# A change to a kernel

A Trainium2 kernel in raw Bass. Each change is traced through the code before it is run; then its result is given, and at the end why.

## The inputs

From the reference program:

~~~python
D_MODEL = 1024
BATCH = 1
SEQ = 128
DEPTH = 1
DEC_BATCH = 1
DEC_SEQ = 1024
PAST_LEN = 256
GRID_W = 64
EPS = 1e-6
HG_HEADS = 4
HG_DK = 128
HG_DV = 128
HG_KW = HG_HEADS * HG_DK
HG_VW = HG_HEADS * HG_DV
HG_CHUNK = 32
LRU_W = D_MODEL // 2
LRU_BLOCKS = 8
LRU_BW = LRU_W // LRU_BLOCKS
CONV_W = 4
LRU_C = 8.0
PK_HEADS = 8
N_KEYS = 128
N_EXPERTS = N_KEYS * N_KEYS
PK_TOPK = 16
PK_DQ = 256
PK_DH = PK_DQ // 2
PK_TOKEN_BLOCK = 128
IN_SIZES = (HG_KW, HG_KW, HG_KW, HG_VW, HG_VW, LRU_W, LRU_W, D_MODEL, D_MODEL)
IN_W = sum(IN_SIZES)
IN_SPLITS = tuple(sum(IN_SIZES[:i + 1]) for i in range(len(IN_SIZES) - 1))
kernel_name = 'hybrid_hgrn2_rglru_peer_diffusion_step'
_drawn_inputs = setup_inputs
def setup_inputs(seed: int = 0) -> dict:
    key = jax.random.key(seed)
    ks = jax.random.split(key, 32)
    D = D_MODEL
    def nrm(k, shape, s):
        return jax.random.normal(k, shape, jnp.float32) * s
    a_c = jax.random.uniform(ks[18], (DEPTH, 2, LRU_W), jnp.float32, 0.9, 0.999)
    sig = a_c ** (1.0 / LRU_C)
    lru_lambda = jnp.log(sig) - jnp.log1p(-sig)
    return {
        'x_prompt': nrm(ks[0], (BATCH, SEQ, D), 1.0),
        'x_sample': nrm(ks[1], (DEC_BATCH, DEC_SEQ, D), 1.0),
        'state_hgrn': nrm(ks[2], (DEC_BATCH, DEPTH, 2, HG_HEADS, HG_DK, HG_DV), 0.5),
        'state_rglru': nrm(ks[3], (DEC_BATCH, DEPTH, 2, LRU_W), 0.5),
        'c': nrm(ks[4], (DEC_BATCH, D), 1.0),
        'c_ctx': nrm(ks[5], (D,), 1.0),
        'w_mod': nrm(ks[6], (DEPTH, D, 6 * D), 0.5 * D ** -0.5),
        'b_mod': nrm(ks[7], (DEPTH, 6 * D), 0.01),
        'norm1': 1.0 + nrm(ks[8], (DEPTH, D), 0.02),
        'w_in': nrm(ks[9], (DEPTH, D, IN_W), D ** -0.5),
        'hg_lb_logits': nrm(ks[10], (2, DEPTH + 1, HG_KW), 0.5),
        'hg_norm': 1.0 + nrm(ks[11], (DEPTH, HG_DV), 0.02),
        'lru_conv_w': nrm(ks[12], (DEPTH, CONV_W, LRU_W), CONV_W ** -0.5),
        'lru_conv_b': nrm(ks[13], (DEPTH, LRU_W), 0.01),
        'lru_w_r': nrm(ks[14], (DEPTH, 2, LRU_BLOCKS, LRU_BW, LRU_BW), LRU_BW ** -0.5),
        'lru_b_r': nrm(ks[15], (DEPTH, 2, LRU_W), 0.01),
        'lru_w_i': nrm(ks[16], (DEPTH, 2, LRU_BLOCKS, LRU_BW, LRU_BW), LRU_BW ** -0.5),
        'lru_b_i': nrm(ks[17], (DEPTH, 2, LRU_W), 0.01),
        'lru_lambda': lru_lambda,
        'w_branch_a': nrm(ks[19], (DEPTH, HG_VW, D), HG_VW ** -0.5),
        'w_branch_b': nrm(ks[20], (DEPTH, LRU_W, D), LRU_W ** -0.5),
        'w_out': nrm(ks[21], (DEPTH, D, D), D ** -0.5),
        'norm2': 1.0 + nrm(ks[22], (DEPTH, D), 0.02),
        'pk_w_q': nrm(ks[23], (DEPTH, D, PK_HEADS * PK_DQ), D ** -0.5),
        'pk_sub_keys': nrm(ks[24], (DEPTH, 2, PK_HEADS, N_KEYS, PK_DH), PK_DH ** -0.5),
        'pk_u': nrm(ks[25], (DEPTH, N_EXPERTS, D), D ** -0.5),
        'pk_v': nrm(ks[26], (DEPTH, N_EXPERTS, D), PK_HEADS ** -0.5),
        'norm_f': 1.0 + nrm(ks[27], (D,), 0.02),
    }
def setup_inputs(seed=0):
    import zlib
    import numpy as np
    out = dict(_drawn_inputs(seed))
    spreads = {}
    factors = {'state_hgrn': 25.897,
     'state_rglru': 3.644,
     'norm1': 3.446,
     'hg_norm': 8.0,
     'lru_b_r': 41.112,
     'lru_b_i': 31.492,
     'norm2': 23.061,
     'norm_f': 9.453,
     'lru_conv_b': 4.316}
    for name, (base, spread) in spreads.items():
        noise = np.random.default_rng([zlib.crc32(name.encode()), seed]).standard_normal(out[name].shape)
        drawn = base * np.exp(spread * noise) if base else spread * noise
        out[name] = __import__('jax').numpy.asarray(drawn.astype(out[name].dtype))
    for name, factor in factors.items():
        out[name] = (out[name] * factor).astype(out[name].dtype)
    return out
~~~

## The kernel

This version passes the check below. Parts that the changes do not touch are left out, as marked.

~~~python
from contextlib import ExitStack
import numpy as np
import concourse.bass as bass
from concourse import mybir
ALU = mybir.AluOpType
ACT = mybir.ActivationFunctionType
F32 = mybir.dt.float32
I32 = mybir.dt.int32
U32 = mybir.dt.uint32
AX_X = mybir.AxisListType.X
P = 128
D = 1024
KD = D // P
N_CTX = 128
N_LAT = 1024
T = N_CTX + N_LAT
TILES = T // P
NCH = 3
CH = T // NCH
GRID_W = 64
# ... lines 21 to 23 left out
CHUNK = 32
# ... lines 25 to 29 left out
PK_HEADS = 8
TOPK = 16
NKEYS = 128
NEG = -3.0e38
RING = 8
ROUNDS = PK_HEADS * TOPK // RING
PAIRS = PK_HEADS // 2
RPP = ROUNDS // PAIRS
DVE_HEAD = 33
GRP = 2
# ... lines 40 to 45 left out
TI = 2 * TILES
# ... lines 47 to 70 left out
A_B = A_RING + RING * 2 * D
assert A_KEY + 16 * P <= A_RING and A_WO + KD * D <= A_END and A_X + 6 * D <= A_SIG
assert A_B >= A_WM - 8
def wait_alone(eng, sem, value):
    eng.wait_ge(sem, value)
    eng.nop(nofuse=True)
class Chain:
    def __init__(self, eng, sem, base=0):
        self.eng, self.sem, self.base, self.n = eng, sem, base, 0
    def __call__(self, ins, alone=False):
        self.n += 1
        ins.then_inc(self.sem, 1)
        if alone:
            wait_alone(self.eng, self.sem, self.base + self.n)
        else:
            self.eng.wait_ge(self.sem, self.base + self.n)
def build(nc, xT, x_tok, cT, w_mod, b_mod, n1T, w_in, par, wri, s0, w_mg, w_out, n2, nf, w_q, keys,
          uv, y_out, hg_out, lru_out, mod_d, x1_d):
    ctx = ExitStack()
    sb = lambda name, shape, dt=F32: nc.alloc_sbuf_tensor(name, shape, dt)
    sem = lambda name: nc.alloc_semaphore(name)
    AR = sb("arena", [P, A_END])
    ident = sb("ident", [P, P])
# ... lines 94 to 106 left out
    PS = nc.alloc_psum_tensor("ps", [P, 8, 512], F32)
# ... lines 108 to 110 left out
    W = AR[:, A_W:A_BUF].rearrange("p (b k c) -> p b k c", b=NB, k=KD)
    buf = lambda n: AR[:, A_BUF + n * T:A_BUF + (n + 1) * T]
    Q, SG, K, CUM = buf(0), [buf(1), buf(2)], [buf(3), buf(4)], buf(5)
    QD, KI, KE = [buf(6), buf(7)], [buf(8), buf(9)], [buf(10), buf(11)]
    V, XC, R, I = buf(12), buf(13), [buf(14), buf(15)], [buf(16), AR[:, A_BUF + 17 * T + 0:A_BUF + 17 * T + 0 + T]]
    XR = AR[:, A_BUF + 17 * T:A_BUF + 17 * T + XR_W]
    S = AR[:, A_S:A_ATT].rearrange("p (n v) -> p n v", n=NS)
    ATT = AR[:, A_ATT:A_KET].rearrange("p (d n t) -> p d n t", d=2, n=2)
    KET = AR[:, A_KET:A_SM].rearrange("p (n j k) -> p n j k", n=2, j=CPT)
    SM = AR[:, A_SM:A_WRI]
# ... lines 121 to 123 left out
    WMOD = AR[:, A_BUF:A_BUF + 2 * 4096].rearrange("p (n k c) -> p n k c", n=2, k=KD)
    MROW = AR[0:2, A_BUF + 8192:A_BUF + 8192 + MODW]
    BROW = AR[0:2, A_BUF + 8192 + MODW:A_BUF + 8192 + 2 * MODW]
    SQ = [AR[:, A_W + n * T:A_W + (n + 1) * T] for n in range(2)]
    RS = AR[:, A_W + 2 * T:A_W + 3 * T]
    Vt = V.rearrange("p (t v) -> p t v", t=TILES)
# ... lines 130 to 158 left out
    def tile_of(it):
        return it if it < TILES else TI - 1 - it
    count, reads, writes = 0, {}, {}
    slot = 0
    for it in range(TI):
        d, tt = it // TILES, tile_of(it)
        first_ctx, first_lat = tt == 0, tt == (1 if d == 0 else TILES - 1)
        for jj in range(CPT):
# ... lines 167 to 171 left out
            last_lat = jj == CPT - 1 and tt == (TILES - 1 if d == 0 else 1)
# ... lines 173 to 183 left out
    LAST_CTX = max(k for _, k, final in writes.values() if final)
    state_of = lambda it, jj: reads[it, jj]
    MG = AR[:, A_MG:A_WM].rearrange("p (k t) -> p k t", k=KD)
    WMG = [AR[:, A_WM + n * WM:A_WM + (n + 1) * WM].rearrange("p (b c) -> p b c", c=P) for n in range(2)]
    SIG = [[AR[:, A_SIG + (2 * n + g) * CH:A_SIG + (2 * n + g + 1) * CH] for g in range(2)] for n in range(2)]
# ... lines 189 to 198 left out
    RG = AR[:, A_RING:A_B].rearrange("p (s c) -> p s c", s=RING)
    bt = lambda n: AR[:, A_B + n * D:A_B + (n + 1) * D]
    XN, XE, H2N, H2C, H2T_, W2B, SH2B, G2B, NFB, _, QQ, DG_, Y, SC_, CD_, OH_ = [bt(n) for n in range(16)]
    assert A_B + 16 * D <= A_END
    H2T = H2T_.rearrange("p (k t) -> p k t", k=KD)
    QS, QTS = QQ[:, 0:512], QQ[:, 512:1024]
    DG = DG_.rearrange("p (s c) -> p s c", s=RING)
    SCS, SCW = SC_[:, 0:512], SC_[:, 512:1024]
    CAND, CANDW = CD_[:, 0:512], CD_[:, 512:1024]
    OH = [OH_[:, 0:512], OH_[:, 512:1024]]
    small = [A_B + 9 * D]
    def sm(*shape, dt=F32):
# ... lines 211 to 213 left out
        assert small[0] <= A_B + 10 * D
# ... lines 215 to 219 left out
    EIDX, GATE = sm(2 * P, dt=U32), sm(2 * P)
    IDXS = sm(2, RING, dt=U32)
    iota = sm(TOPK)
    SV, SI, SIF = sm(4, TOPK), sm(4, TOPK, dt=U32), sm(4, TOPK)
    BEST, POS = sm(2, TOPK), sm(2, TOPK, dt=U32)
    PRE, GEL, COEF, st = sm(RING), sm(RING), sm(RING), sm(8)
    PHL = sb("places", [P, 2, 2, TOPK], U32)[:]
    PHF, EE = sb("places_f", [P, 2, 2, TOPK])[:], sb("key_numbers", [P, 2, 2, TOPK])[:]
    l_wq, l_rows, l_rows2, l_g2, l_nf = sem("l_wq"), sem("l_rows"), sem("l_rows_lat"), sem("l_g2"), sem("l_nf")
    l_xn, l_xe = sem("l_xn"), sem("l_xe")
    n_sq, n_sd, h2_r, h2t_r, h2t_e = sem("n_square"), sem("n_sd"), sem("h2_ready"), sem("h2T_ready"), sem("h2T_evac")
    q_r, q_e, qt_r, qt_e, sc_r, sc_e = (sem(x) for x in ("q_ready", "q_evac", "qT_ready", "qT_evac",
                                                         "scores_ready", "scores_evac"))
    top_r, ge_r = sem("top_ready"), sem("gate_exp_ready")
    c_pair, c_front, c_end = sem("pair_step"), sem("front_step"), sem("end_step")
    pair_done, idx_r = sem("pair_done"), sem("round_index_ready")
    gathered = [sem(f"gathered{n}") for n in range(RING)]
    dots, gel_r, coef_r, diag_r, v_used = (sem(x) for x in ("dots", "gelu_ready", "coef_ready", "diag_ready",
# ... lines 238 to 244 stand in the diff
        for n in range(2):
            sp.dma_start(WMG[n], w_mg[n]).then_inc(l_wm[n], 16)
        sp.dma_start(WO, w_out).then_inc(l_wo, 16)
        with sp.Fori(0, KD // 2 - 1) as i:
            for u in range(2):
                sp.wait_ge(mg_ready, i * 2 * NCH + (u + 1) * NCH)
                sp.dma_start(WMG[u], w_mg[2 * i + 2 + u]).then_inc(l_wm[u], 16)
        sp.wait_ge(mg_free, NMG)
        sp.wait_ge(md_out, 16)
        for s in range(2):
            sp.dma_start(XT[4 + s], row(mod_d[s, 2 * D:3 * D])).then_inc(l_g1, 16)
# ... lines 256 to 259 left out
        sp.dma_start(KEYS, keys).then_inc(l_wq, 16)
        for t in range(TILES):
            sp.wait_ge(x1_r, t + 1)
            sp.dma_start(x1_d[t], XT[2 + t % 2]).then_inc(x1_st[t % 2], 16)
            if t + 2 < TILES:
                sp.dma_start(XT[t % 2], x_tok[t + 2]).then_inc(l_xt[t % 2], 16)
        sp.wait_ge(x1_st[0], 16 * ((TILES + 1) // 2))
        sp.wait_ge(x1_st[1], 16 * (TILES // 2))
        sp.dma_start(XN, x1_d[0]).then_inc(l_xn, 16)
        sp.dma_start(XE, x1_d[0]).then_inc(l_xe, 16)
        sp.dma_start(W2B, row(mod_d[0, 4 * D:5 * D])).then_inc(l_rows, 16)
        sp.dma_start(Y, row(n2)).then_inc(l_rows, 16)
        sp.dma_start(SH2B, row(mod_d[0, 3 * D:4 * D])).then_inc(l_rows, 16)
        sp.dma_start(G2B, row(mod_d[0, 5 * D:6 * D])).then_inc(l_g2, 16)
        sp.dma_start(NFB, row(nf)).then_inc(l_nf, 16)
        sp.wait_ge(h2_r, 1)
        sp.dma_start(W2B, row(mod_d[1, 4 * D:5 * D])).then_inc(l_rows2, 16)
        sp.dma_start(SH2B, row(mod_d[1, 3 * D:4 * D])).then_inc(l_rows2, 16)
        sp.dma_start(XN, x1_d[1]).then_inc(l_xn, 16)
        def tile(t, last):
            if not last:
                sp.wait_ge(h2_r, t + 2)
                sp.dma_start(XN, x1_d[t + 2]).then_inc(l_xn, 16)
            sp.wait_ge(y_r, t + 1)
            sp.dma_start(y_out[t], Y).then_inc(y_st, 16)
            sp.dma_start(XE, x1_d[t + 1]).then_inc(l_xe, 16)
        tile(0, False)
        sp.dma_start(G2B, row(mod_d[1, 5 * D:6 * D])).then_inc(l_g2, 16)
        with sp.Fori(1, TILES - 2) as t:
            tile(t, False)
        tile(TILES - 2, True)
        sp.wait_ge(y_r, TILES)
        sp.dma_start(y_out[TILES - 1], Y).then_inc(y_st, 16)
        sp.wait_ge(y_st, 16 * TILES)
        sp.wait_ge(st_out, 48 * HEADS)
    def stage_b_pool(pool):
        pool.wait_ge(x1_r, TILES)
        nc.gpsimd.iota(iota, pattern=[[1, TOPK]], base=0, channel_multiplier=0,
                       allow_small_or_imprecise_dtypes=True).then_inc(it_r, 1)
        def fetch(r, par_, first=False):
            pool.wait_ge(idx_r, r + 1)
            for s in range(RING):
                if not first:
                    wait_alone(pool, v_used, r * RING + (s + 1 - RING))
                nc.gpsimd.indirect_dma_start(
                    out=RG[:, s, :], out_offset=None, in_=uv,
                    in_offset=bass.IndirectOffsetOnAxis(ap=IDXS[:, par_, s:s + 1], axis=0),
                ).then_inc(gathered[s], 16)
        fetch(0, 0, first=True)
        fetch(1, 1)
        with pool.Fori(0, (TILES * ROUNDS - 2) // 2) as i:
            fetch(i * 2 + 2, 0)
            fetch(i * 2 + 3, 1)
    def stage_b_pe(pe):
        with pe.Fori(0, KD // 2) as i:
            for u in range(2):
                pe.wait_ge(l_wm[u], i * 16 + 16)
                for n in range(NCH):
                    b = 4 * ((u * NCH + n) % 2)
                    sl = slice(n * CH, (n + 1) * CH)
                    for g, (src, w0, nk) in enumerate(((hT, 0, KD), (hT, KD, KD), (oA, 2 * KD, HEADS),
                                                       (hB, 2 * KD + HEADS, HEADS))):
                        for k in range(nk):
                            mm = nc.tensor.matmul(PS[:, b + g, 0:CH], WMG[u][:, w0 + k, :], src[:, k, sl],
                                                  start=(k == 0), stop=(k == nk - 1))
                    mm.then_inc(mg_ready, 1)
# ... lines 326 to 329 left out
        for t in range(TILES):
            if t >= 2:
                pe.wait_ge(mix_f, t - 1)
            for n in range(2):
                for k in range(KD):
                    mm = nc.tensor.matmul(PS[:, 2 * (t % 2) + n, :], MG[:, k, t * P:(t + 1) * P],
                                          WO[:, k, n * 512:(n + 1) * 512], start=(k == 0), stop=(k == KD - 1))
            mm.then_inc(mix_r, 1)
        pe.wait_ge(mix_f, TILES)
        pe.wait_ge(l_wq, 80)
        def front(tn):
            pe.wait_ge(h2_r, tn + 1)
            for k in range(KD):
# ... lines 343 to 365 stand in the diff
                    pe.wait_ge(diag_r, n0)
                    for n in range(2):
# ... lines 368 to 398 stand in the diff
            for u in range(2):
                for n in range(NCH):
                    c = u * NCH + n
                    act.wait_ge(mg_ready, i * 2 * NCH + c + 1)
# ... lines 403 to 465 stand in the diff
        with dve.Fori(0, KD // 2) as i:
            for u in range(2):
                for n in range(NCH):
                    c = u * NCH + n
                    dve.wait_ge(mg_sig, i * 2 * NCH + c + 1)
                    for g in range(2):
                        ins = v.tensor_tensor(SIG[c % 2][g], PS[:, 4 * (c % 2) + 2 + g, 0:CH], SIG[c % 2][g],
                                              ALU.mult)
                    ins.then_inc(mg_ch, 1)
                    dve.wait_ge(mg_ch, i * 2 * NCH + c + 1)
                    v.tensor_tensor(MG[:, i * 2 + u, n * CH:(n + 1) * CH], SIG[c % 2][0], SIG[c % 2][1],
                                    ALU.add).then_inc(mg_free, 1)
        dve.wait_ge(l_g1, 32)
        for t in range(TILES):
# ... lines 480 to 484 left out
            v.tensor_tensor(o, PS[:, 2 * (t % 2):2 * (t % 2) + 2, :].rearrange("p b c -> p (b c)"), g1,
                            ALU.mult).then_inc(mix_f, 1)
            dve.wait_ge(mix_f, t + 1)
            dve.wait_ge(l_xt[t % 2], 16 * (t // 2 + 1))
            v.tensor_tensor(o, o, XT[t % 2], ALU.add).then_inc(x1_r, 1)
        def front(tn, rows):
            ch = Chain(dve, c_front, tn * FRONT_STEPS)
            dve.wait_ge(n_sd, tn + 1)
            rows()
            ch(v.reciprocal(st[:, 4:5], st[:, 1:2]))
# ... lines 495 to 559 stand in the diff
            sl = slice(g * GRP, (g + 1) * GRP)
# ... lines 561 to 633 stand in the diff
    def _(sp):
        sp.dma_start(cs[:], cT).then_inc(l_c, 16)
        sp.dma_start(n1[:], n1T).then_inc(l_c, 16)
        for c in range(2):
            sp.dma_start(WMOD[:, c], w_mod[c]).then_inc(l_mw[c], 16)
        sp.dma_start(BROW, b_mod).then_inc(l_b, 16)
        sp.dma_start(hT, xT).then_inc(l_x, 16)
        for c in range(2, MODC):
            sp.wait_ge(m_ready, c - 1)
            sp.dma_start(WMOD[:, c % 2], w_mod[c]).then_inc(l_mw[c % 2], 16)
# ... lines 644 to 648 left out
        def params(h):
            sp.dma_start(pr[:], par[h]).then_inc(l_par, 16)
            for half in range(2):
                a = half * 64
                sp.dma_start(WRI[a:a + 64, :, a:a + 64], wri[h, half]).then_inc(l_par, 16)
# ... lines 654 to 665 left out
        with sp.Fori(0, HEADS - 1) as h:
# ... lines 667 to 675 left out
    def _(pool):
        ch = Chain(pool, s_ms)
        ch(nc.gpsimd.memset(ones[:], 1.0))
        keep = dict(fill=0.0)
        ch(nc.gpsimd.affine_select(out=mask_f[:], in_=ones[:], compare_op=ALU.is_ge, fill=0.0, base=0,
                                   pattern=[[1, P]], channel_multiplier=-1))
        ch(nc.gpsimd.affine_select(out=mask_b[:], in_=ones[:], compare_op=ALU.is_ge, fill=0.0, base=0,
                                   pattern=[[-1, P]], channel_multiplier=1))
        ch(nc.gpsimd.affine_select(out=ident[:], in_=mask_f[:], compare_op=ALU.is_ge, fill=0.0, base=0,
# ... lines 685 to 699 left out
    def _(pe):
        pe.wait_ge(s_silu, 1)
        for c in range(MODC):
# ... lines 703 to 705 left out
            for k in range(KD):
                mm = nc.tensor.matmul(PS[0:2, c % 2, :], cs[:, k, :], WMOD[:, c % 2, k, :],
                                      start=(k == 0), stop=(k == KD - 1))
            mm.then_inc(m_ready, 1)
        pe.wait_ge(s_c, 1)
        pe.wait_ge(m_evac, MODC)
        for n in range(2 * KD):
            mm = nc.tensor.transpose(PS[:, 2, 2 * n:2 * n + 2], MROW[:, n * P:(n + 1) * P], ident[0:2, 0:2])
        mm.then_inc(t_ready, 1)
        for k in range(KD):
            pe.wait_ge(sq_r, k + 1)
            for n in range(NCH):
                mm = nc.tensor.matmul(PS[:, 3 + n, 0:CH], ones[:], SQ[k % 2][:, n * CH:(n + 1) * CH],
                                      start=(k == 0), stop=(k == KD - 1))
            mm.then_inc(ssq_r, 1)
        pe.wait_ge(h_ready, KD)
        with pe.Fori(0, HEADS) as h:
            def z_bank(b, n, rel=False):
# ... lines 724 to 726 left out
                return PS[:, n, 0:CH]
            for b in range(NB):
                pe.wait_ge(l_w[b], h * 16 + 16)
                for n in range(NCH):
                    z = z_bank(b, n)
                    if b == B_V:
                        for u in range(CH // P):
                            t = n * (CH // P) + u
                            for k in range(KD):
                                mm = nc.tensor.matmul(z[:, u * P:(u + 1) * P], hT[:, k, t * P:(t + 1) * P],
                                                      W[:, b, k, :], start=(k == 0), stop=(k == KD - 1))
                    else:
                        for k in range(KD):
                            mm = nc.tensor.matmul(z, W[:, b, k, :], hT[:, k, n * CH:(n + 1) * CH],
                                                  start=(k == 0), stop=(k == KD - 1))
                    mm.then_inc(z_ready, 1)
# ... lines 743 to 749 left out
            def scores(it):
                d, tt = it // TILES, tile_of(it)
                if it % TILES == 0:
                    pe.wait_ge(k_r[d], h + 1)
                sl = slice(tt * P, (tt + 1) * P)
                nc.tensor.transpose(PS[:, 3, 0:P], KE[d][:, sl], ident[:]).then_inc(ket_r, 1)
                if it:
                    pe.wait_ge(att_m, h * TI + it)
                nc.tensor.matmul(PS[:, 4, 0:P], KI[d][:, sl], QD[d][:, sl],
                                 start=True, stop=True).then_inc(att_r, 1)
                pe.wait_ge(ket_e, h * TI + it + 1)
                for j in range(CPT):
                    mm = nc.tensor.matmul(PS[:, 5 + it % 2, j * P:(j + 1) * P], KET[:, it % 2, j, :],
                                          Vt[:, tt, :], start=True, stop=True)
                mm.then_inc(ds_r, 1)
            def outputs(it):
                d, tt = it // TILES, tile_of(it)
# ... lines 767 to 769 left out
                nc.tensor.matmul(PS[:, 7, 0:P], Vt[:, tt, :], ATT[:, d, it % 2, :], start=True, stop=False)
                for jj in range(CPT):
                    j = jj if d == 0 else CPT - 1 - jj
                    st, cnt = state_of(it, jj)
# ... lines 774 to 776 left out
                    mm = nc.tensor.matmul(PS[:, 7, j * CHUNK:(j + 1) * CHUNK], st, QD[d][:, c],
                                          start=False, stop=(jj == CPT - 1))
                mm.then_inc(o_r, 1)
# ... lines 780 to 792 left out
    def _(act):
        A = nc.scalar.activation
        act.wait_ge(l_c, 32)
        A(cs[:], cs[:], ACT.Silu).then_inc(s_silu, 1)
        act.wait_ge(l_x, 16)
        for k in range(KD):
            if k >= 2:
                act.wait_ge(ssq_r, k - 1)
            A(SQ[k % 2], hT[:, k, :], ACT.Square).then_inc(sq_r, 1)
        act.wait_ge(ssq_r, KD)
        act.wait_ge(s_c, 1)
        for n in range(NCH):
            last = A(RS[:, n * CH:(n + 1) * CH], PS[:, 3 + n, 0:CH], ACT.Sqrt, bias=eps[:], scale=1.0 / D)
        last.then_inc(sd_r, 1)
        act.wait_ge(h_ready, KD)
        act.wait_ge(s_c, 2)
        with act.Fori(0, HEADS) as h:
            def evac(b, n, out, func, in_=None, **kw):
                act.wait_ge(z_ready, h * ZC + b * NCH + n + 1)
                return A(out, PS[:, n, 0:CH] if in_ is None else in_, func, **kw)
# ... lines 813 to 816 left out
            A(ps_[:, 8:12], ps_[:, 4:8], ACT.Exp)
            A(ps_[:, 16:18], ps_[:, 14:16], ACT.Exp, scale=-1.0).then_inc(pa[1], 1)
            act.wait_ge(pa[2], h + 1)
            A(ps_[:, 20:22], ps_[:, 18:20], ACT.Ln).then_inc(pa[3], 1)
# ... lines 821 to 823 left out
            A(SG[0], SG[0], ACT.Ln).then_inc(lf_r[0], 1)
            block_out(B_FB, SG[1], ACT.Sigmoid)
            def exps(d):
                act.wait_ge(cum_r[d], h + 1)
                A(QD[d], CUM, ACT.Exp)
                A(KI[d], CUM, ACT.Exp, scale=-1.0)
                e = CHUNK - 1 if d == 0 else 0
                ends = CUM.rearrange("p (c t) -> p c t", t=CHUNK)[:, :, e]
                A(dec[:, d, :], ends, ACT.Exp).then_inc(e_r[d], 1)
                act.wait_ge(tc_r[d], h + 1)
                A(KE[d], KE[d], ACT.Exp).then_inc(e3_r[d], 1)
            act.wait_ge(f_r[1], h + 1)
            A(SG[1], SG[1], ACT.Ln).then_inc(lf_r[1], 1)
# ... lines 837 to 840 left out
            for n in range(NCH):
                lo = N_CTX if n == 0 else 0
                rows = (CH - lo) // GRID_W
                src = PS[:, n, lo:CH].rearrange("p (r c) -> p r c", c=GRID_W)
                evac(B_XR, n, xl[:, r0:r0 + rows, :], ACT.Copy, in_=src).then_inc(z_free, 1)
# ... lines 846 to 855 left out
            for d in range(2):
                A(R[d], R[d], ACT.Tanh, scale=ps_[:, 34 + d:35 + d]).then_inc(s_act, 1)
            act.wait_ge(s_act, h * 2 + 2)
            for d in range(2):
                A((CUM, SG[1])[d], R[d], ACT.Sqrt).then_inc(t2_r[d], 1)
# ... lines 861 to 873 left out
    def _(dve):
        v = nc.vector
        ch = Chain(dve, s_dv)
        dve.wait_ge(l_b, 16)
        for c in range(MODC):
            dve.wait_ge(m_ready, c + 1)
            sl = slice(c * 512, (c + 1) * 512)
            v.tensor_tensor(MROW[:, sl], PS[0:2, c % 2, :], BROW[:, sl], ALU.add).then_inc(m_evac, 1)
# ... lines 882 to 888 left out
        for k in range(KD):
            for s, sl in enumerate((slice(0, N_CTX), slice(N_CTX, T))):
                ins = v.scalar_tensor_tensor(out=hT[:, k, sl], in0=hT[:, k, sl], scalar=w1[:, k, s:s + 1],
# ... lines 892 to 894 left out
            for s, sl in enumerate((slice(0, N_CTX), slice(N_CTX, T))):
                ins = v.tensor_scalar(hT[:, k, sl], hT[:, k, sl], sh1[:, k, s:s + 1], None, ALU.add)
            ins.then_inc(h_ready, 1)
# ... lines 898 to 900 left out
        with dve.Fori(0, HEADS) as h:
# ... lines 902 to 912 left out
            v.tensor_scalar(ps_[:, 18:20], ps_[:, 16:18], 1.0, None, ALU.add).then_inc(pa[2], 1)
# ... lines 914 to 928 left out
            def forget(d):
# ... lines 930 to 932 left out
                v.tensor_scalar(K[d], SG[d], -1.0, 1.0, ALU.mult, ALU.add).then_inc(f_r[d], 1)
# ... lines 934 to 1098 left out
~~~

## The check

Each version is built for the chip and then run in the instruction-level simulator with its race detector on. The run must end, and the outputs must be finite and agree with the reference within bounds. A version can fail by a data race, a semaphore race, a deadlock, NaN or inf, wrong values, a read of memory that it has not written, or a refusal by the build. The simulator fills memory that was never written with NaN and refuses most reads of bytes that still belong to an earlier tile.

## Change 1, to the kernel above

~~~diff
--- before.py
+++ after.py
@@ -238,7 +238,7 @@
                                                             "v_used"))
     acc_free, e_sq, e_sd, y_r, y_st = (sem(x) for x in ("acc_free", "end_square", "end_sd", "y_ready", "y_stored"))
     it_r = sem("iota_ready")
-    PAIR_STEPS, FRONT_STEPS, END_STEPS = 16, 2, 3
+    PAIR_STEPS, FRONT_STEPS, END_STEPS = 16, 2, 2
     def row(ap):
         return ap.partition_broadcast(P)
     def stage_b_sp(sp):
@@ -343,23 +343,33 @@
                 mm = nc.tensor.transpose(PS[:, 2 + k // 4, (k % 4) * P:(k % 4 + 1) * P],
                                          H2N[:, k * P:(k + 1) * P], ident[:])
             mm.then_inc(h2t_r, 1)
-            wait_alone(pe, h2t_e, tn + 1)
-        def pair(tn, i):
-            m = tn * PAIRS + i + 1
-            for k in range(KD):
+        def queries(tn, i, ks):
+            if ks[0] == 0:
+                wait_alone(pe, h2t_e, tn + 1)
+            for k in ks:
                 mm = nc.tensor.matmul(PS[:, 4, :], H2T[:, k, :], WQ[:, k, bass.ds(i * 512, 512)],
                                       start=(k == 0), stop=(k == KD - 1))
-            mm.then_inc(q_r, 1)
-            pe.wait_ge(q_e, m)
+            if ks[-1] == KD - 1:
+                mm.then_inc(q_r, 1)
+        def turn(tn, i):
+            pe.wait_ge(q_e, tn * PAIRS + i + 1)
             for c in range(4):
                 mm = nc.tensor.transpose(PS[:, 5, c * P:(c + 1) * P], QS[:, c * P:(c + 1) * P], ident[:])
             mm.then_inc(qt_r, 1)
-            pe.wait_ge(qt_e, m)
+        def score(tn, i):
+            pe.wait_ge(qt_e, tn * PAIRS + i + 1)
             for c in range(4):
                 mm = nc.tensor.matmul(PS[:, 6, c * P:(c + 1) * P], QTS[:, c * P:(c + 1) * P],
                                       KEYS[:, bass.ds(i * 512 + c * P, P)], start=True, stop=True)
             mm.then_inc(sc_r, 1)
-        def rounds(t, i):
+        def pair(tn, i):
+            queries(tn, i, range(KD))
+            turn(tn, i)
+            score(tn, i)
+        def pair_between(tn, i):
+            return {2: lambda: queries(tn, i, range(4)), 3: lambda: queries(tn, i, range(4, KD)),
+                    4: lambda: turn(tn, i), 5: lambda: score(tn, i)}
+        def rounds(t, i, between):
             for q in range(RPP):
                 for s in range(RING):
                     n0 = (t * ROUNDS + i * RPP + q) * RING + s + 1
@@ -368,31 +378,25 @@
                         mm = nc.tensor.matmul(PS[:, n, :], DG[:, s, :], RG[:, s, D + n * 512:D + (n + 1) * 512],
                                               start=False, stop=False, skip_group_check=True)
                     mm.then_inc(v_used, 1)
-        def clear():
+                    at = (q * RING + s + 1) / GRP - 1
+                    if at in between:
+                        between[at]()
+        def tile(t, first=False, last=False):
+            if not first:
+                pe.wait_ge(acc_free, t)
             for n in range(2):
                 nc.tensor.matmul(PS[:, n, :], zero[:], zero[:, 0:1].to_broadcast([P, 512]),
                                  start=True, stop=False, skip_group_check=True)
-        def tile(t):
-            pe.wait_ge(acc_free, t)
-            clear()
-            front(t + 1)
-            with pe.Fori(0, PAIRS) as i:
-                pair(t + 1, i)
-                rounds(t, i)
+            rounds(t, 0, {} if last else {1: lambda: front(t + 1)} | pair_between(t + 1, 0))
+            with pe.Fori(1, PAIRS) as i:
+                rounds(t, i, {} if last else pair_between(t + 1, i))
         front(0)
         with pe.Fori(0, PAIRS) as i:
             pair(0, i)
-        clear()
-        front(1)
-        with pe.Fori(0, PAIRS) as i:
-            pair(1, i)
-            rounds(0, i)
+        tile(0, first=True)
         with pe.Fori(1, TILES - 1) as t:
             tile(t)
-        pe.wait_ge(acc_free, TILES - 1)
-        clear()
-        with pe.Fori(0, PAIRS) as i:
-            rounds(TILES - 1, i)
+        tile(TILES - 1, last=True)
     def stage_b_act(act):
         A = nc.scalar.activation
         with act.Fori(0, KD // 2) as i:
@@ -403,63 +407,67 @@
                     for g in range(2):
                         ins = A(SIG[c % 2][g], PS[:, 4 * (c % 2) + g, 0:CH], ACT.Sigmoid)
                     ins.then_inc(mg_sig, 1)
-        def front(tn):
+        def row_norm(tn):
             act.wait_ge(l_xn, tn * 16 + 16)
             A(QQ, XN, ACT.Square, accum_out=st[:, 0:1]).then_inc(n_sq, 1)
             act.wait_ge(n_sq, tn + 1)
             A(st[:, 1:2], st[:, 0:1], ACT.Sqrt, bias=eps[:], scale=1.0 / D).then_inc(n_sd, 1)
+        def rows_out(tn):
             act.wait_ge(h2t_r, tn + 1)
             for n in range(2):
                 cp = A(H2T_[:, n * 512:(n + 1) * 512], PS[:, 2 + n, :], ACT.Copy)
             cp.then_inc(h2t_e, 1)
-        def pair(tn, i):
-            m = tn * PAIRS + i
-            act.wait_ge(q_r, m + 1)
+        def queries_out(tn, i):
+            act.wait_ge(q_r, tn * PAIRS + i + 1)
             A(QS, PS[:, 4, :], ACT.Copy).then_inc(q_e, 1)
-            act.wait_ge(qt_r, m + 1)
+        def turned_out(tn, i):
+            act.wait_ge(qt_r, tn * PAIRS + i + 1)
             A(QTS, PS[:, 5, :], ACT.Copy).then_inc(qt_e, 1)
-            act.wait_ge(sc_r, m + 1)
+        def scores_out(tn, i):
+            act.wait_ge(sc_r, tn * PAIRS + i + 1)
             A(SCS, PS[:, 6, :], ACT.Copy).then_inc(sc_e, 1)
         def gates(tn, i):
             act.wait_ge(top_r, tn * PAIRS + i + 1)
             A(BEST, BEST, ACT.Exp).then_inc(ge_r, 1)
-        def rounds(t, i, qs):
-            def diag(q, g):
-                n = (t * ROUNDS + i * RPP + q) * (RING // GRP) + g
-                act.wait_ge(coef_r, n + 1)
-                for s in range(g * GRP, (g + 1) * GRP):
-                    A(DG[:, s, :], ident[:], ACT.Copy, scale=COEF[:, s:s + 1]).then_inc(diag_r, 1)
-            todo = None
-            for q in qs:
+        def pair_between(tn, i):
+            return {4: lambda: queries_out(tn, i), 5: lambda: turned_out(tn, i), 6: lambda: scores_out(tn, i),
+                    14: lambda: gates(tn, i)}
+        def rounds(t, i, between):
+            for q in range(RPP):
                 for g in range(RING // GRP):
                     n = (t * ROUNDS + i * RPP + q) * (RING // GRP) + g
                     act.wait_ge(dots, n + 1)
                     sl = slice(g * GRP, (g + 1) * GRP)
                     A(GEL[:, sl], PRE[:, sl], ACT.Gelu_apprx_tanh).then_inc(gel_r, 1)
-                    if todo:
-                        diag(*todo)
-                    todo = (q, g)
-            diag(*todo)
+                    at = q * (RING // GRP) + g
+                    if at in between:
+                        between[at]()
+                    act.wait_ge(coef_r, n + 1)
+                    for s in range(g * GRP, (g + 1) * GRP):
+                        A(DG[:, s, :], ident[:], ACT.Copy, scale=COEF[:, s:s + 1]).then_inc(diag_r, 1)
         def end(t):
             act.wait_ge(e_sq, t + 1)
             A(st[:, 3:4], st[:, 2:3], ACT.Sqrt, bias=eps[:], scale=1.0 / D).then_inc(e_sd, 1)
-        def tile(t):
-            front(t + 1)
-            with act.Fori(0, PAIRS) as i:
-                pair(t + 1, i)
-                rounds(t, i, (0, 1))
-                gates(t + 1, i)
-                rounds(t, i, (2, 3))
-            end(t)
-        front(0)
+        def tile(t, first=False, last=False):
+            between = {}
+            if not first:
+                between |= {3: lambda: end(t - 1)}
+            if not last:
+                between |= {0: lambda: row_norm(t + 1), 2: lambda: rows_out(t + 1)} | pair_between(t + 1, 0)
+            rounds(t, 0, between)
+            with act.Fori(1, PAIRS) as i:
+                rounds(t, i, {} if last else pair_between(t + 1, i))
+        row_norm(0)
+        rows_out(0)
         with act.Fori(0, PAIRS) as i:
-            pair(0, i)
+            queries_out(0, i)
+            turned_out(0, i)
+            scores_out(0, i)
             gates(0, i)
-        tile(0)
+        tile(0, first=True)
         with act.Fori(1, TILES - 1) as t:
             tile(t)
-        with act.Fori(0, PAIRS) as i:
-            rounds(TILES - 1, i, (0, 1, 2, 3))
+        tile(TILES - 1, last=True)
         end(TILES - 1)
     def stage_b_dve(dve):
         v = nc.vector
@@ -495,65 +503,90 @@
             ch(v.scalar_tensor_tensor(out=H2N, in0=XN, scalar=st[:, 4:5], in1=W2B, op0=ALU.mult, op1=ALU.mult))
             v.tensor_tensor(H2N, H2N, SH2B, ALU.add).then_inc(h2_r, 1)
             assert ch.n == FRONT_STEPS
-        def top16(ch, n, vals, idx, src, work):
+        class Top16:
             lo, hi = slice(0, 8), slice(8, 16)
-            for c in range(n):
-                ins = v.max(vals(c, lo), src(c))
-            ch(ins, alone=True)
-            for c in range(n):
-                v.match_replace(work(c), vals(c, lo), src(c), NEG)
-                ins = v.max_index(idx(c, lo), vals(c, lo), src(c))
-            ch(ins, alone=True)
-            for c in range(n):
-                ins = v.max(vals(c, hi), work(c))
-            ch(ins, alone=True)
-            for c in range(n):
-                ins = v.max_index(idx(c, hi), vals(c, hi), work(c))
-            ch(ins)
-        def pair(tn, i):
-            m = tn * PAIRS + i
-            ch = Chain(dve, c_pair, m * PAIR_STEPS)
-            wait_alone(dve, sc_e, m + 1)
-            top16(ch, 4, lambda c, s: SV[:, c, s], lambda c, s: SI[:, c, s],
-                  lambda c: SCS[:, c * P:(c + 1) * P], lambda c: SCW[:, c * P:(c + 1) * P])
-            v.tensor_copy(SIF, SI)
-            sv = SV.rearrange("p (a h) k -> p a h k", h=2)
-            four = [P, 2, TOPK, TOPK]
-            cand = CAND.rearrange("p (a x y) -> p a x y", a=2, x=TOPK)
-            ch(v.tensor_tensor(cand, sv[:, :, 0, :].unsqueeze(3).to_broadcast(four),
-                               sv[:, :, 1, :].unsqueeze(2).to_broadcast(four), ALU.add), alone=True)
-            half = TOPK * TOPK
-            top16(ch, 2, lambda c, s: BEST[:, c, s], lambda c, s: POS[:, c, s],
-                  lambda c: CAND[:, c * half:(c + 1) * half], lambda c: CANDW[:, c * half:(c + 1) * half])
-            v.tensor_copy(EE[:, 0, :, 0:1], BEST[:, :, 0:1])
-            v.tensor_scalar(PHL[:, 0], POS, 4, None, ALU.logical_shift_right)
-            ch(v.tensor_scalar(PHL[:, 1], POS, TOPK - 1, None, ALU.bitwise_and))
-            v.tensor_tensor(BEST, BEST, EE[:, 0, :, 0:1].to_broadcast([P, 2, TOPK]),
-                            ALU.subtract).then_inc(top_r, 1)
-            ch(v.tensor_copy(PHF, PHL))
-            sif = SIF.rearrange("p (a h) k -> p a h k", h=2)
-            oh = [x.rearrange("p (a x y) -> p a x y", a=2, x=TOPK) for x in OH]
-            for z in range(2):
-                ins = v.tensor_tensor(oh[z], PHF[:, z].unsqueeze(3).to_broadcast(four),
-                                      iota.unsqueeze(1).unsqueeze(1).to_broadcast(four), ALU.is_equal)
-            ch(ins)
-            for z in range(2):
-                ins = v.tensor_tensor(oh[z], oh[z], sif[:, :, z, :].unsqueeze(2).to_broadcast(four), ALU.mult)
-            ch(ins)
-            for z in range(2):
-                ins = v.tensor_reduce(EE[:, z], oh[z], AX_X, ALU.add)
-            ch(ins)
-            at = bass.ds(i * 2 * TOPK + P, 2 * TOPK)
-            v.scalar_tensor_tensor(out=EIDX[:, at], in0=EE[:, 0].rearrange("p a k -> p (a k)"),
-                                   scalar=float(NKEYS), in1=EE[:, 1].rearrange("p a k -> p (a k)"),
-                                   op0=ALU.mult, op1=ALU.add)
-            dve.wait_ge(ge_r, m + 1)
-            ch(v.tensor_reduce(st[:, 5:7], BEST, AX_X, ALU.add))
-            ch(v.reciprocal(st[:, 5:7], st[:, 5:7]))
-            v.tensor_tensor(GATE[:, at].rearrange("p (a k) -> p a k", a=2), BEST,
-                            st[:, 5:7].unsqueeze(2).to_broadcast([P, 2, TOPK]), ALU.mult).then_inc(pair_done, 1)
-            dve.wait_ge(pair_done, m + 1)
-            assert ch.n == PAIR_STEPS, ch.n
+            def __init__(self, ch, n, vals, idx, src, work):
+                self.ch, self.n, self.vals, self.idx, self.src, self.work = ch, n, vals, idx, src, work
+            def best8(self):
+                for c in range(self.n):
+                    ins = v.max(self.vals(c, self.lo), self.src(c))
+                self.ch(ins, alone=True)
+            def places8(self):
+                for c in range(self.n):
+                    v.match_replace(self.work(c), self.vals(c, self.lo), self.src(c), NEG)
+                    ins = v.max_index(self.idx(c, self.lo), self.vals(c, self.lo), self.src(c))
+                self.ch(ins, alone=True)
+            def next8(self):
+                for c in range(self.n):
+                    ins = v.max(self.vals(c, self.hi), self.work(c))
+                self.ch(ins, alone=True)
+            def next_places8(self):
+                for c in range(self.n):
+                    ins = v.max_index(self.idx(c, self.hi), self.vals(c, self.hi), self.work(c))
+                self.ch(ins)
+        four, half = [P, 2, TOPK, TOPK], TOPK * TOPK
+        sv, sif = (x.rearrange("p (a h) k -> p a h k", h=2) for x in (SV, SIF))
+        oh = [x.rearrange("p (a x y) -> p a x y", a=2, x=TOPK) for x in OH]
+        class Pair:
+            def __init__(self, tn, i):
+                self.m, self.i = tn * PAIRS + i, i
+                self.ch = Chain(dve, c_pair, self.m * PAIR_STEPS)
+                self.keys = Top16(self.ch, 4, lambda c, s: SV[:, c, s], lambda c, s: SI[:, c, s],
+                                  lambda c: SCS[:, c * P:(c + 1) * P], lambda c: SCW[:, c * P:(c + 1) * P])
+                self.sums = Top16(self.ch, 2, lambda c, s: BEST[:, c, s], lambda c, s: POS[:, c, s],
+                                  lambda c: CAND[:, c * half:(c + 1) * half],
+                                  lambda c: CANDW[:, c * half:(c + 1) * half])
+                self.at = bass.ds(i * 2 * TOPK + P, 2 * TOPK)
+            def keys_best(self):
+                wait_alone(dve, sc_e, self.m + 1)
+                self.keys.best8()
+            def candidates(self):
+                self.keys.next_places8()
+                v.tensor_copy(SIF, SI)
+                cand = CAND.rearrange("p (a x y) -> p a x y", a=2, x=TOPK)
+                self.ch(v.tensor_tensor(cand, sv[:, :, 0, :].unsqueeze(3).to_broadcast(four),
+                                        sv[:, :, 1, :].unsqueeze(2).to_broadcast(four), ALU.add), alone=True)
+            def sums_next(self):
+                self.sums.next8()
+                self.sums.next_places8()
+            def places(self):
+                ch = self.ch
+                v.tensor_copy(EE[:, 0, :, 0:1], BEST[:, :, 0:1])
+                v.tensor_scalar(PHL[:, 0], POS, 4, None, ALU.logical_shift_right)
+                ch(v.tensor_scalar(PHL[:, 1], POS, TOPK - 1, None, ALU.bitwise_and))
+                v.tensor_tensor(BEST, BEST, EE[:, 0, :, 0:1].to_broadcast([P, 2, TOPK]),
+                                ALU.subtract).then_inc(top_r, 1)
+                ch(v.tensor_copy(PHF, PHL))
+            def key_numbers(self):
+                for z in range(2):
+                    ins = v.tensor_tensor(oh[z], PHF[:, z].unsqueeze(3).to_broadcast(four),
+                                          iota.unsqueeze(1).unsqueeze(1).to_broadcast(four), ALU.is_equal)
+                self.ch(ins)
+                for z in range(2):
+                    ins = v.tensor_tensor(oh[z], oh[z], sif[:, :, z, :].unsqueeze(2).to_broadcast(four), ALU.mult)
+                self.ch(ins)
+            def experts(self):
+                ch, at = self.ch, self.at
+                for z in range(2):
+                    ins = v.tensor_reduce(EE[:, z], oh[z], AX_X, ALU.add)
+                ch(ins)
+                v.scalar_tensor_tensor(out=EIDX[:, at], in0=EE[:, 0].rearrange("p a k -> p (a k)"),
+                                       scalar=float(NKEYS), in1=EE[:, 1].rearrange("p a k -> p (a k)"),
+                                       op0=ALU.mult, op1=ALU.add)
+                dve.wait_ge(ge_r, self.m + 1)
+                ch(v.tensor_reduce(st[:, 5:7], BEST, AX_X, ALU.add))
+                ch(v.reciprocal(st[:, 5:7], st[:, 5:7]))
+                v.tensor_tensor(GATE[:, at].rearrange("p (a k) -> p a k", a=2), BEST,
+                                st[:, 5:7].unsqueeze(2).to_broadcast([P, 2, TOPK]), ALU.mult).then_inc(pair_done, 1)
+                dve.wait_ge(pair_done, self.m + 1)
+                assert ch.n == PAIR_STEPS, ch.n
+            def between(self):
+                return {6: self.keys_best, 7: self.keys.places8, 8: self.keys.next8, 9: self.candidates,
+                        10: self.sums.best8, 11: self.sums.places8, 12: self.sums_next, 13: self.places,
+                        14: self.key_numbers, 15: self.experts}
+            def at_once(self):
+                for _, step in sorted(self.between().items()):
+                    step()
         def coef(t, i, q, g):
             n = (t * ROUNDS + i * RPP + q) * (RING // GRP) + g
             dve.wait_ge(gel_r, n + 1)
@@ -561,73 +594,94 @@
             v.tensor_tensor(COEF[:, sl], GEL[:, sl],
                             GATE[:, bass.ds(i * RPP * RING + q * RING + g * GRP, GRP)],
                             ALU.mult).then_inc(coef_r, 1)
-        def rounds(t, i, qs, copies=True):
+        def rounds(t, i, between, last=False):
             todo = None
-            for q in qs:
+            for q in range(RPP):
                 for g in range(RING // GRP):
                     for s in range(g * GRP, (g + 1) * GRP):
                         dve.wait_ge(gathered[s], (t * ROUNDS + i * RPP + q) * 16 + 16)
                         ins = v.tensor_tensor_reduce(RG[:, s, 0:D], RG[:, s, 0:D], H2C, 1.0, 0.0, ALU.mult,
                                                      ALU.add, PRE[:, s:s + 1])
+                        if todo:
+                            coef(t, i, *todo)
+                            todo = None
                     ins.then_inc(dots, 1)
-                    if todo:
-                        coef(t, i, *todo)
                     todo = (q, g)
-                if copies:
+                    at = q * (RING // GRP) + g
+                    if at in between:
+                        between[at]()
+                if not last or q < 2:
                     v.tensor_copy(IDXS[:, q % 2, :], EIDX[:, bass.ds(i * RPP * RING + (q + 2) * RING, RING)])\
                         .then_inc(idx_r, 1)
             coef(t, i, *todo)
         def shift():
-            v.tensor_copy(H2C, H2N)
             v.tensor_copy(EIDX[:, 0:P], EIDX[:, P:2 * P])
-            return v.tensor_copy(GATE[:, 0:P], GATE[:, P:2 * P])
-        def end(t):
-            ch = Chain(dve, c_end, t * END_STEPS)
-            dve.wait_ge(v_used, (t + 1) * ROUNDS * RING)
-            dve.wait_ge(l_g2, 32 if not isinstance(t, int) or t else 16)
-            if not isinstance(t, int) or t:
-                dve.wait_ge(y_st, t * 16)
-            v.tensor_tensor(Y, PS[:, 0:2, :].rearrange("p b c -> p (b c)"), G2B, ALU.mult).then_inc(acc_free, 1)
-            dve.wait_ge(acc_free, t + 1)
-            dve.wait_ge(l_xe, t * 16 + 16)
-            ch(v.tensor_tensor(Y, Y, XE, ALU.add))
-            v.tensor_tensor_reduce(XE, Y, Y, 1.0, 0.0, ALU.mult, ALU.add, st[:, 2:3]).then_inc(e_sq, 1)
-            dve.wait_ge(e_sd, t + 1)
-            ch(v.reciprocal(st[:, 7:8], st[:, 3:4]))
-            v.scalar_tensor_tensor(out=Y, in0=Y, scalar=st[:, 7:8], in1=NFB, op0=ALU.mult,
-                                   op1=ALU.mult).then_inc(y_r, 1)
-            ch(shift())
-            assert ch.n == END_STEPS, ch.n
-        def tile(t):
-            front(t + 1, lambda: dve.wait_ge(l_rows2, 32))
-            with dve.Fori(0, PAIRS) as i:
-                rounds(t, i, (0, 1))
-                pair(t + 1, i)
-                rounds(t, i, (2, 3))
-            end(t)
+            v.tensor_copy(GATE[:, 0:P], GATE[:, P:2 * P])
+            v.tensor_copy(H2C, H2N).then_inc(c_shift, 1)
+        class End:
+            def __init__(self, t):
+                self.t, self.ch = t, Chain(dve, c_end, t * END_STEPS)
+            def read_sum(self):
+                t = self.t
+                dve.wait_ge(v_used, (t + 1) * ROUNDS * RING)
+                dve.wait_ge(l_g2, 32 if not isinstance(t, int) or t else 16)
+                if not isinstance(t, int) or t:
+                    dve.wait_ge(y_st, t * 16)
+                v.tensor_tensor(Y, PS[:, 0:2, :].rearrange("p b c -> p (b c)"), G2B, ALU.mult).then_inc(acc_free, 1)
+            def residual(self):
+                t = self.t
+                dve.wait_ge(acc_free, t + 1)
+                dve.wait_ge(l_xe, t * 16 + 16)
+                self.ch(v.tensor_tensor(Y, Y, XE, ALU.add))
+                v.tensor_tensor_reduce(XE, Y, Y, 1.0, 0.0, ALU.mult, ALU.add, st[:, 2:3]).then_inc(e_sq, 1)
+            def norm(self):
+                dve.wait_ge(e_sd, self.t + 1)
+                self.ch(v.reciprocal(st[:, 7:8], st[:, 3:4]))
+                v.scalar_tensor_tensor(out=Y, in0=Y, scalar=st[:, 7:8], in1=NFB, op0=ALU.mult,
+                                       op1=ALU.mult).then_inc(y_r, 1)
+                assert self.ch.n == END_STEPS, self.ch.n
+        def tile(t, prev=True, last=False):
+            between = {}
+            if prev:
+                end = End(t - 1)
+                between |= {0: end.read_sum, 2: end.residual, 4: end.norm}
+            if not last:
+                between |= {1: lambda: front(t + 1, lambda: dve.wait_ge(l_rows2, 32))}
+                between |= Pair(t + 1, 0).between()
+            rounds(t, 0, between)
+            with dve.Fori(1, PAIRS - last) as i:
+                rounds(t, i, {} if last else Pair(t + 1, i).between())
+            if last:
+                rounds(t, PAIRS - 1, {}, last=True)
+            else:
+                dve.wait_ge(dots, (t + 1) * ROUNDS * (RING // GRP))
+                dve.wait_ge(coef_r, (t + 1) * ROUNDS * (RING // GRP))
+                dve.wait_ge(idx_r, (t + 1) * ROUNDS + 2)
+                shift()
+                dve.wait_ge(c_shift, t + 3)
         def first_rows():
             dve.wait_ge(l_rows, 48)
             v.scalar_tensor_tensor(out=W2B, in0=W2B, scalar=1.0, in1=Y, op0=ALU.add, op1=ALU.mult)
         dve.wait_ge(it_r, 1)
         front(0, first_rows)
         with dve.Fori(0, PAIRS) as i:
-            pair(0, i)
+            Pair(0, i).at_once()
         dve.wait_ge(l_nf, 16)
-        shift().then_inc(c_shift, 1)
+        shift()
         dve.wait_ge(c_shift, 1)
         for q in range(2):
             v.tensor_copy(IDXS[:, q, :], EIDX[:, q * RING:(q + 1) * RING]).then_inc(idx_r, 1)
         dve.wait_ge(l_rows2, 32)
         v.scalar_tensor_tensor(out=W2B, in0=W2B, scalar=1.0, in1=Y, op0=ALU.add, op1=ALU.mult).then_inc(c_shift, 1)
         dve.wait_ge(c_shift, 2)
-        tile(0)
+        tile(0, prev=False)
         with dve.Fori(1, TILES - 1) as t:
             tile(t)
-        with dve.Fori(0, PAIRS - 1) as i:
-            rounds(TILES - 1, i, (0, 1, 2, 3))
-        rounds(TILES - 1, PAIRS - 1, (0, 1))
-        rounds(TILES - 1, PAIRS - 1, (2, 3), copies=False)
-        end(TILES - 1)
+        tile(TILES - 1, last=True)
+        end = End(TILES - 1)
+        end.read_sum()
+        end.residual()
+        end.norm()
     c_shift = sem("shifted")
     block = ctx.enter_context(nc.Block())
     @block.sync
~~~

### Trace

1. The diff in order.
   - Constants: `END_STEPS` goes from 3 to 2.
   - PE: `pair` splits into `queries`, `turn`, `score` (banks 4, 5, 6; `q_r`, `qt_r`, `sc_r`). The `h2t_e` wait moves to the first query matmul. `rounds` takes `between`, keyed by group. `tile` clears banks 0 and 1 after `acc_free`.
   - ACT: `front` splits into `row_norm` and `rows_out`, `pair` into three copies. `diag` follows its own group's Gelu. `end(t - 1)` sits at group 3 of tile t.
   - DVE: `Top16`, `Pair` and `End` become step objects. The end of tile t-1 runs inside tile t at groups 0, 2, 4. `coef` follows the next group's first dot. `shift` is reordered and carries `c_shift`.
   - SP and Pool are not altered.

2. Keys and counts. `at = (q * RING + s + 1) / GRP - 1` gives 0.0, 0.5, 1.0, up to 15.0; 1.0 hashes as 1, so the lookup fires once per group. On DVE keys 0, 2, 4, 1 and 6 to 15 do not collide; on ACT 3, 0, 2 and 4, 5, 6, 14 do not; on PE 1 and 2 to 5 do not. A Pair makes 4 + 1 + 4 + 2 + 2 + 3 = 16 chain steps, equal to `PAIR_STEPS`. End makes 1 + 1 = 2. Both asserts hold.

3. Does the group pipeline lock between DVE and ACT in tile 0? DVE at group k does the dots, `between[k]`, one dot of group k+1, then `coef(k)`, which waits `gel_r`. ACT at group k waits `dots` k+1, issues Gelu, runs its step, then waits `coef_r` k+1. Group 0: `row_norm(1)` needs `l_xn` 32; SP issues `XN` from `x1_d[1]` after `h2_r` 1, before its `tile`. Group 1: DVE `front(1)` needs `n_sd` 2, issued by ACT at group 0. PE at group 1 needs `h2_r` 2; ACT at group 2 needs `h2t_r` 2. Group 3's queries feed `queries_out` at 4, then 5, then 6. DVE `keys_best` at 6 needs `sc_e`, which ACT issues after Gelu 6, and `dots` for group 6 is already issued. `top_r` comes at 13, `gates` at 14, `experts` at 15. Each wait looks to a step already issued, so tile 0 runs through.

4. Are buffers reused safely there? `QQ` is written by `row_norm` while it holds `QS` and `QTS`; `scores_out` of the preceding pair waited `sc_r`, so PE had finished reading both. `H2T_` is rewritten only after that same wait. `PRE`, `COEF` and `DG` slots return in the next round only after `gathered[s]`; that gather waited `v_used`, which followed the diagonal and its coefficient. `st` columns 0, 1, 4 (front), 2, 3, 7 (end) and 5, 6 (pair) are disjoint. These close on the named waits.

5. `shift` and `c_shift`. The prologue brings it to 1, then `W2B` to 2. Tile 0 waits `t + 3` = 3 after its shift, tile 7 waits 10. Before shifting, tile t waits `dots` (t+1)*64, `coef_r` (t+1)*64 and `idx_r` (t+1)*16 + 2; the two prologue copies plus 16 per tile make exactly that. `H2C`, `GATE` and `EIDX` are therefore free of earlier readers.

6. The moved end. In tile t, `end = End(t - 1)`. The first caller with `prev` is the first trip of `with dve.Fori(1, TILES - 1) as t: tile(t)`, that is t = 1, so the object stands for End(0). Which waits does it issue? In `read_sum`: `dve.wait_ge(v_used, (t + 1) * ROUNDS * RING)` gives 128, which PE reaches at the end of tile 0. Next is `dve.wait_ge(l_g2, 32 if not isinstance(t, int) or t else 16)`. The loop counter is a run-time value, as the `isinstance` test itself presumes, so `t - 1` is an expression and not an `int`. The threshold is fixed at 32 for every trip, the first included. Before the change `end(0)` was called from the unrolled `tile(0)` with the Python integer 0, which chose 16; that peeled call is gone.

7. Can `l_g2` reach 32 there? Its increments on SP are `sp.dma_start(G2B, row(mod_d[0, 5 * D:6 * D])).then_inc(l_g2, 16)` in the prologue, and `sp.dma_start(G2B, row(mod_d[1, 5 * D:6 * D])).then_inc(l_g2, 16)` after `tile(0, False)`. SP's `tile(0, False)` contains `sp.wait_ge(y_r, 1)`, so the second DMA is not issued before `y_r` is 1. As the Trainium skill puts it for DMA, a semaphore wait happens on the issuing sequencer before dispatch, so SP stands there. `y_r` is incremented only in `End.norm`, on DVE, first for End(0) at group 4 of tile 1, behind `read_sum` at group 0 on the same stream.

8. The cycle is closed: DVE at tile 1, group 0 waits `l_g2` >= 32 with the value at 16; SP waits `y_r` >= 1 with the value at 0. Could another increment break it? The left-out SP lines 256 to 259 come just before `KEYS` on `l_wq`, whose waited total is 80; five DMAs fit it, so those four lines are accounted for by the query weights and the first two `XT` loads. Every printed `l_g2` increment is one of the two above. The other engines stop too: PE stands at `pe.wait_ge(acc_free, t)` with t = 1, and `acc_free` would come from the instruction after the blocked wait; ACT at group 0 of tile 1 waits `coef_r`, which DVE issues later.

9. Remaining places. `y_st` in the first trip is 0 * 16, met at once. For End(1) onward the y-store and `XE` load precede the next `read_sum` and `residual`. In the last tile `PAIRS - last` is 3 and the final call drops the copies for q = 2, 3, so `idx_r` ends at 128, matching Pool's 128 fetches. None of this is reached.

10. Weighing: tile 0 shows no unordered access in the printed lines, and the stop at the first trip of tile 1 holds on every schedule, since it depends on threshold values alone. The forecast is a hang, with DVE and SP waiting on each other through `l_g2` and `y_r`.

Verdict before the run: it deadlocks (chance of passing: 4 in 100).

### Result

The version deadlocked.

~~~text
DeadlockException: Deadlock detected!
simulate(): machine quiescent with 15 timeline(s) still parked — deadlock:
  Core 0: DVE waits for SP, SP waits for DVE.
  The program has branches, so an instruction said to be still to come may never run.
  Core 0: DVE is stuck at I-7595 (FusedRegOps, just before kernel.py:630): l_g2 (Sem182) is 16 and must be >= 32. SP I-296 (DMACopy, kernel.py:287) would add 16, but comes 2 instructions after I-294, where SP is stuck.
  Core 0: SP is stuck at I-294 (DMACopy, kernel.py:284): y_ready (Sem220) is 0 and must be >= 1. DVE I-6225 (TensorScalarPtr, kernel.py:640) would add 1, but comes 42 instructions after I-7595, where DVE is stuck; 2 more instructions would add to it.
  Core 0: PL is stuck at I-503 (EventSemaphore, just before kernel.py:304): v_used (Sem216) is 128 and must be >= 129. PE I-2478 (Matmult, kernel.py:378) would add 1, but comes 4 instructions after I-2468, where PE is stuck; 127 more instructions would add to it.
  Core 0: ACT is stuck at I-3980 (Activation, kernel.py:447): coef_ready (Sem214) is 64 and must be >= 65. DVE I-6158 (TensorTensor, kernel.py:594) would add
~~~

## Trying a fix

Steps 6 to 8 found this fault: DVE's `l_g2` at 16 against 32 is the run-time threshold of End(0), and SP's `y_ready` at 0 against 1 is the store wait before the second G2B load. Peeling tile 1 restores the integer threshold 16.

~~~diff
--- before.py
+++ after.py
@@ -676,5 +676,6 @@
         dve.wait_ge(c_shift, 2)
         tile(0, prev=False)
-        with dve.Fori(1, TILES - 1) as t:
+        tile(1)
+        with dve.Fori(2, TILES - 1) as t:
             tile(t)
         tile(TILES - 1, last=True)
~~~

With `tile(1)` unrolled, End(0) holds the integer 0 and waits for 16; SP overwrites `G2B` only after `y_r` 1, which follows that read. The loop starts with End(1), whose 32 is then reachable. Step and semaphore counts stay the same. The remaining risk is a fault in the moved end from tile 1 on, which the deadlock kept from running; the printed waits there appear to close. Chance of passing: 86 in 100.

The patched version passed the check.

The patch cures the fault: End(0) now waits for the count that one `G2B` load gives, and the later ends keep 32. The run confirms the cause, and that the moved end, stopped before at its `l_g2` wait, passes from tile 1 on; the patched version was not run on a chip. It leaves the moved end inside the next tile, as the change set out to do, and unrolls one more tile on DVE.

## Why change 1 failed

The rule comes from the code: a wait cannot be met by an increment queued behind its own consequence. The earlier kernel was protected because unrolled `tile(0)` called `end(0)` with the integer 0, so the test chose the count that the first `G2B` load alone supplies. A chip would hang as well (not run); the Trainium skill's page on debugging hangs lists unsatisfiable semaphore waits as a cause.

The trace in hindsight. The forecast of the hang was right. Steps 6 and 7 decided it: the threshold on the first trip, and the second `G2B` load behind `y_r`. Step 9 is false in "`idx_r` ends at 128, matching Pool's 128 fetches": with 9 tiles the count is 2 + 8 * 16 + 14 = 144, and Pool makes 2 + 142 = 144 fetches. Step 2 is slightly false in its list of values for `at`: the first value is -0.5, not 0.0, but -0.5 is no key, so the lookup still fires once per group. Step 8 rested on left-out lines when it assigned them to the query weights and the first two `XT` loads; the message settles that they do not raise `l_g2`: SP had passed them when it stopped, and the count stood at 16, which the first `G2B` load alone gives. It also confirms ACT at `coef_r` 64 of 65. PE at `acc_free` is likely only, since the printed part does not name that wait.

To carry over. When an unrolled first call moves into a run-time loop with a shifted index, re-evaluate for the first trip every threshold that a test at build time chooses, as `isinstance(t, int)` does here. Then check that the increment it now demands is not queued behind a signal that the waiting stream gives only after that wait.
